# A change to a kernel

A Trainium2 kernel in raw Bass. Each change is traced through the code before it is run; then its result is given, and at the end why.

## The inputs

From the reference program:

~~~python
D_MODEL = 1024
BATCH = 1
SEQ = 512
DEPTH = 1
DEC_BATCH = 8
DEC_SEQ = 8
PAST_LEN = 2048
PAGE_SIZE = 128
HEAD_DIM = 64
SCALE = HEAD_DIM ** -0.5
BLOCK = 128
STEPS = 128
POOL_WINDOWS = (2, 4, 8, 16)
POOL_GROUPS = len(POOL_WINDOWS)
POOL_CH = 128
POOL_WIDTH = POOL_GROUPS * POOL_CH
POOL_OUT = D_MODEL // POOL_GROUPS
POOL_STATE = max(POOL_WINDOWS) - 1
DIL_GROUPS = ((STEPS * 1, 1), (STEPS * 4, 4), (STEPS * 16, 16))
N_DIL = len(DIL_GROUPS)
DIL_HEADS = 4
DIL_WIDTH = N_DIL * DIL_HEADS * HEAD_DIM
DIL_OUT = DIL_HEADS * HEAD_DIM
SWA_WINDOW = STEPS
SWA_HEADS = 8
SWA_KV_HEADS = 2
SWA_GROUP = SWA_HEADS // SWA_KV_HEADS
N_BUCKETS = 32
MAX_DISTANCE = 2048
N_ATTN_HEADS = N_DIL * DIL_HEADS + SWA_HEADS
N_EXPERTS = 64
TOP_K = 8
EXPERT_FF = 256
SHARED_FF = 256
ROUTED_SCALE = 2.5
MOE_BLOCK = 128
EPS = 1e-6
IN_WIDTH = sum(IN_SPLITS)
kernel_name = 'hybrid_pool_dilated_swa_moe_step'
~~~

The reference program's inputs, by name, type and shape:

~~~text
x_prompt: float32 [1, 512, 1024]
x_sample: float32 [8, 8, 1024]
cache_b1: float32 [1, 8, 128, 2, 4, 64]
cache_b2: float32 [1, 8, 512, 2, 4, 64]
cache_b3: float32 [1, 8, 2048, 2, 4, 64]
cache_c: float32 [1, 8, 128, 2, 2, 64]
state_pool: float32 [1, 8, 15, 512]
c_prompt: float32 [1, 1024]
c_sample: float32 [8, 1024]
rel_bias: float32 [32, 20]
w_ada: float32 [1, 1024, 6144]
b_ada: float32 [1, 6144]
g_pre_mix: float32 [1, 1024]
g_post_mix: float32 [1, 1024]
g_pre_ffn: float32 [1, 1024]
g_post_ffn: float32 [1, 1024]
w_in: float32 [1, 1024, 6656]
pool_w: float32 [1, 4, 128, 256]
pool_scale: float32 [1, 1024]
w_b_up: float32 [1, 256, 1024]
w_c_up: float32 [1, 512, 1024]
sinks: float32 [1, 8]
w_out: float32 [1, 1024, 1024]
w_router: float32 [1, 1024, 64]
router_bias: float32 [1, 64]
we_gate: float32 [1, 64, 1024, 256]
we_up: float32 [1, 64, 1024, 256]
we_down: float32 [1, 64, 256, 1024]
ws_gate: float32 [1, 1024, 256]
ws_up: float32 [1, 1024, 256]
ws_down: float32 [1, 256, 1024]
~~~

## The kernel

This version passes the check below. Parts that the changes do not touch are left out, as marked.

~~~python
from contextlib import ExitStack
import numpy as np
import concourse.bass as bass
from concourse import mybir
F32 = mybir.dt.float32
I32 = mybir.dt.int32
U32 = mybir.dt.uint32
ACT = mybir.ActivationFunctionType
ALU = mybir.AluOpType
AX = mybir.AxisListType.X
P = 128
D = 1024
KD = D // P
SEQ = 512
NB, NT = 8, 8
NS = NB * NT
TOK = SEQ + NS
PT_ = SEQ // P
TILES = PT_ + 1
HD = 64
SCALE = HD ** -0.5
POOLW = (2, 4, 8, 16)
PSTATE = 15
GATE0 = 3584
NE, TOPK, FF = 64, 8, 256
RSCALE = 2.5
EPS = 1e-6
MASK = -1e30
NBLK = (TOK * TOPK + NE * (P - 1)) // P // 2 * 2 + 2
CACHE = (128, 512, 2048)
BINS = 33
GW = 384
NK = 136
SK = P + NS
def parts(t):
    return P if t < PT_ else NS
def toks(t):
    return slice(t * P, t * P + parts(t))
def plan():
    fills = []
    ring = {"set": list(range(8)), "n": 0}
    def fill(key, who, bank=None):
        if bank is None:
            bank = ring["set"][ring["n"] % len(ring["set"])]
            ring["n"] += 1
        fills.append((key, who, bank))
# ... lines 47 to 121 left out
    for m in range(KD):
        for h in range(2):
            for what in ("ga", "gb", "gc"):
                fill((what, m, h), "A")
            for what in ("oa", "ob", "oc"):
                fill((what, m, h), "D")
    def routed(t):
        fill(("h2T", t, 0), "A")
        fill(("h2T", t, 1), "D")
        fill(("rt", t), "A")
    def shared_down(t):
        fill(("saT", t), "A")
        fill(("sy", t, 0), "A")
        fill(("sy", t, 1), "A")
# ... lines 136 to 156 left out
UNITS = ([(k, t, p) for k in (1, 2) for t in range(4) for p in range(2)]
         + [(0, t, p) for t in range(4) for p in range(2)]
         + [("C", t, p) for t in range(4) for p in range(4)])
LAGT, LAGO = 2, 3
NKF = 54
COMBINE_AT = 27
def heads(unit):
    kind, _, p = unit
    return [2 * p, 2 * p + 1] if kind == "C" else [p, p + 2]
def key_blocks(unit):
    kind, t, _ = unit
    if kind in (1, 2):
        return [(t, 0)]
    return ([(t - 1, 0)] if t else []) + [(t, P)]
def head_cols(unit):
    return P if unit[0] in (1, 2) else 2 * P
def after_unit(u):
    if u < 0 or u >= len(UNITS):
        return []
    out = []
    kind, t, p = UNITS[u]
    if kind == "C" and p == 3:
        out.append(("ocT", t))
    if u == COMBINE_AT + 3:
        out += [("bT", t) for t in range(PT_)]
    return out
def key_fills():
    blocks = [("C", b, 0, 0) for b in range(NB)]
    blocks += [(0, b, 0, p) for b in range(NB) for p in range(2)]
    blocks += [(1, b, r, p) for b in range(NB) for r in range(4) for p in range(2)]
    blocks += [(2, b, r, p) for b in range(NB) for r in range(8) for p in range(2)]
    return [blocks[4 * n:4 * n + 4] for n in range(NKF)]
def loads():
# ... lines 190 to 192 left out
    for kv in "KV":
        for key in [("c0", 0), ("c1", 0), ("c1", 1)] + [("c2", q) for q in range(4)]:
            out.append(((kv,) + key, n % 4))
            n += 1
    out.append((("wc",), 0))
    for m in range(KD):
        out.append((("gate", m), 1 + m % 3))
    out += [(("wout", 0), 0), (("wout", 1), 1), (("wsgu",), 2), (("wsd",), 3)]
    return out
SLOT = 4096
A_HT = 4 * SLOT
A_QT = A_HT + KD * TOK
A_KT = A_QT + 10 * TOK
A_KTM = A_KT + 7 * TOK
A_VTM = A_KTM + TILES * 896
A_ZT = A_VTM + TILES * 896
A_BT = A_ZT + 4 * TOK
A_OCT = A_BT + 2 * TOK
A_SC = A_OCT + 4 * TOK
ARENA = 52480
UE = 16 + SEQ + NB * (PSTATE + NT)
def consts():
    def bucket(d):
        n = np.asarray(d, np.int64)
        log = np.log(np.maximum(n, 1) / 16) / np.log(2048 / 16)
        return np.where(n < 16, n, np.minimum(16 + (log * 16).astype(np.int64), 31))
# ... lines 219 to 254 left out
def build(nc, x_prompt, x_sample, cache_b1, cache_b2, cache_b3, cache_c, state_pool, c_prompt, c_sample,
# ... lines 256 to 259 left out
    PLAN = plan()
    INDEX = {key: n for n, (key, _, _) in enumerate(PLAN)}
    RANK = {}
    for n, (key, who, _) in enumerate(PLAN):
        RANK[key] = sum(1 for k in PLAN[:n] if k[1] == who)
    LOADS = loads()
    KEYS = key_fills()
    caches = (cache_b1, cache_b2, cache_b3)
    outs_p, outs_s = (b1_p, b2_p, b3_p), (b1_s, b2_s, b3_s)
    with ExitStack() as ctx:
        def sem(name):
            return ctx.enter_context(nc.semaphore(name))
        def sb(name, shape, dt=F32):
            return ctx.enter_context(nc.sbuf_tensor(name, shape, dt))
        arena = sb("arena", [P, ARENA])
        def at(off, *dims):
            n = int(np.prod(dims))
            v = arena[:, off:off + n]
            if len(dims) == 2:
                v = v.rearrange("p (a b) -> p a b", b=dims[1])
            if len(dims) == 3:
                v = v.rearrange("p (a b c) -> p a b c", b=dims[1], c=dims[2])
            return v
# ... lines 283 to 302 left out
        psb = [ctx.enter_context(nc.psum_tensor(f"bank{n}", [P, 512], F32))[:, :] for n in range(8)]
# ... lines 304 to 307 left out
        toep = nc.dram_tensor("toep", [20, P, GW], F32, kind="Internal").ap()
        sbias = nc.dram_tensor("sbias", [20, NT, NK], F32, kind="Internal").ap()
        mods = nc.dram_tensor("mods", [9, 6, D], F32, kind="Internal").ap()
        fold = nc.dram_tensor("fold", [2, SEQ, 264], F32, kind="Internal").ap()
        h2rows = nc.dram_tensor("h2rows", [TOK, D], F32, kind="Internal").ap()
        yacc = nc.dram_tensor("yacc", [TOK + P, D], F32, kind="Internal").ap()
        slot = [at(n * SLOT, SLOT) for n in range(4)]
# ... lines 315 to 363 left out
        gsig = at(A_KTM, 6, 288)
        msum = at(A_KTM + 6 * 288, 4, 288)
        A_H2 = 24576
        A_W1 = A_QT
        h2T = at(A_HT, KD, TOK)
        mixed = at(A_H2 + 4608, TILES, D)
        ysh = mixed
        x1 = at(A_H2 + 9728, TILES, D)
        A_M = A_H2 + 14848
# ... lines 373 to 376 left out
        A_R = A_M + 9 * D
# ... lines 378 to 384 left out
        starts = at(A_R + 1408, 4, NE)
        top8 = at(A_R + 1664, TILES, TOPK)
        idxf = at(A_R + 1704, TILES, TOPK)
        rowk = at(A_R + 1744, TILES, TOPK)
        slotf = at(A_R + 1784, TILES, TOPK)
        blkf = at(A_R + 1824, TILES, TOPK)
        rowi = arena[:, A_R + 1864:A_R + 1904].bitcast(U32)
        sloti = arena[:, A_R + 1904:A_R + 1944].bitcast(I32)
        idxu = arena[:, A_R + 1944:A_R + 1984].bitcast(U32)
        rowtok = arena[:, A_R + 1984:A_R + 1984 + NBLK + 2].bitcast(U32)
        bexpf = at(A_R + 2104, 8)
        topm = [at(A_W1 + 6144 + 512 * t, TOPK, NE) for t in range(PT_)] + [at(7168, TOPK, NE)]
        prod = at(A_M + 2560, TOPK * NE)
        ohslot = at(A_M + 3072, TOPK, P)
        ohblk = at(A_M + 4096, 2, TOPK * NBLK)
        sgat = at(6144, 3, 256)
        saT = at(6912, 2, P)
        wexp = [at(n * A_W1, 6144) for n in range(2)]
        xg = at(A_M, 2, D)
        xT = at(A_M + 2048, 2, D)
        act3 = at(A_M + 4096, 6, FF)
        aT = at(A_M + 5632, 2, FF)
        yb = at(A_M + 6144, 2, D)
        g2mod = at(8 * D, 2, D)
# ... lines 409 to 441 left out
        wgu_in = [sem("wgu_in0"), sem("wgu_in1")]
        wd_in = [sem("wd_in0"), sem("wd_in1")]
# ... lines 444 to 446 left out
        t_done, xt_act, xt_dve, gu_done, e_ready, a_ready, at_done, at_ready, d_done, y_act, y_dve = (
            sem(n) for n in ("t_done", "xt_act", "xt_dve", "gu_done", "e_ready", "a_ready", "at_done",
                             "at_ready", "d_done", "y_act", "y_dve"))
# ... lines 450 to 453 left out
        def wait_fill(eng, key):
            eng.wait_ge(fills_done, INDEX[key] + 1)
            return psb[PLAN[INDEX[key]][2]]
        def wait_emptied(eng, key):
            eng.wait_ge(emptied[PLAN[INDEX[key]][1]], RANK[key] + 1)
        def bank_for(pe, key):
            n = INDEX[key]
            bank = PLAN[n][2]
            for m in range(n - 1, -1, -1):
                if PLAN[m][2] == bank:
                    wait_emptied(pe, PLAN[m][0])
                    break
            return psb[bank]
        def slot_of(key):
            return next(s for k, s in LOADS if k == key)
        def pieces(key):
            n = {"ada": 1, "in": 1, "wc": 1, "gate": 3, "wout": 1, "wsgu": 2, "wsd": 2}.get(key[0])
            if n is None:
                n = {"c0": 2, "c1": 4, "c2": 2}[key[1]]
            return n
        def slot_total(key):
            s = slot_of(key)
            total = 0
            for k, q in LOADS:
                if q == s:
                    total += 16 * pieces(k)
                if k == key:
                    return total
        def wait_load(eng, key):
            eng.wait_ge(slot_in[slot_of(key)], slot_total(key))
            return slot[slot_of(key)]
        LAST = {("ada", g): ("ada", g) for g in range(12)}
# ... lines 486 to 496 left out
        VORD = [("c0", 0), ("c1", 0), ("c1", 1), ("c2", 0), ("c2", 1), ("c2", 2), ("c2", 3)]
        COPY_AT = [("k", 0, 0), ("k", 2, 0), ("v", 0, 0), ("v", 2, 0), ("S", 4), ("S", 16), ("ga", 1, 0), ("ga", 4, 0)]
        U_OUTS = 2
        COPIES = 5 * NB
        KV_OUTS = 2 * (4 * 2 + 2 + 4)
# ... lines 502 to 507 left out
        blocki = at(A_R + 2240, 3, P).bitcast(I32)
# ... lines 509 to 511 left out
        def _(sp):
            def load(key):
                s = slot_of(key)
                before = None
# ... lines 516 to 603 left out
            def sample_rows(q):
                return bass.AP(tensor=mods.tensor, offset=(6 + q) * D, ap=[[6 * D, NB], [0, NT], [1, D]])
            def spread(to, rows, done):
                for n, q in enumerate(rows):
                    sp.dma_start(to[:, 2 * n, :], mods[0:1, q, :].broadcast_to([P, D])).then_inc(done, 16)
                    sp.dma_start(to[0:NS, 2 * n + 1, :], sample_rows(q)).then_inc(done, 16)
# ... lines 610 to 682 left out
            for key in kload[3:]:
                load(key)
            for key, _ in LOADS:
                if key[0] == "V":
                    load(key)
            sp.wait_ge(fills_done, INDEX[("SnC",)] + 1)
            sp.dma_start(wb, w_b_up[0].rearrange("(k p) n -> p k n", p=P)).then_inc(merge_in, 16)
            sp.dma_start(pw, pool_w[0].rearrange("g c o -> c g o")).then_inc(merge_in, 16)
            for m in range(3):
                load(("gate", m))
            load(("wc",))
            sp.dma_start(x1[:, 0:PT_, :], x_prompt[0].rearrange("(t p) d -> p t d", p=P)).then_inc(xres_in, 16)
            sp.dma_start(x1[0:NS, PT_, :], x_sample.rearrange("b t d -> (b t) d")).then_inc(xres_in, 16)
            for m in range(3, KD):
                load(("gate", m))
            load(("wout", 1))
            load(("wsd",))
            load(("wout", 0))
            sp.wait_ge(mix_ready, 2 * KD)
            sp.wait_ge(mods_out, 32)
            spread(gmod, (2,), gmod_in)
            spread(modf, (4, 3), modf_in)
            sp.dma_start(const2, const[:, P:3 * P].rearrange("p (a b) -> p a b", b=P)).then_inc(moe_in, 16)
            sp.dma_start(rbias, router_bias.broadcast_to([P, NE])).then_inc(moe_in, 16)
            load(("wsgu",))
            for t in range(TILES):
                n = parts(t)
# ... lines 710 to 713 left out
            def expert_weights(j, e, done):
                if done is not None:
                    sp.wait_ge(gu_done, done)
                sp.dma_start(wexp[j][:, 0:2048],
                             we_gate[0, e].rearrange("a (p k) n -> p (a k n)", k=KD)).then_inc(wgu_in[j], 16)
                sp.dma_start(wexp[j][:, 2048:4096],
                             we_up[0, e].rearrange("a (p k) n -> p (a k n)", k=KD)).then_inc(wgu_in[j], 16)
                if done is not None:
                    sp.wait_ge(d_done, done)
                sp.dma_start(wexp[j][:, 4096:6144],
                             we_down[0, e].rearrange("a (p k) n -> p (a k n)", k=2)).then_inc(wd_in[j], 16)
            for j in range(2):
                expert_weights(j, slice(j, j + 1), None)
# ... lines 727 to 735 left out
            n_pairs = sp.value_load(pairs[0:1, 0:1], min_val=1, max_val=NBLK // 2)
            sp.wait_ge(d_done, 2 * n_pairs + 2)
            sp.dma_start(g2mod[:, 0, :], mods[0:1, 5, :].broadcast_to([P, D])).then_inc(g2_in, 16)
            sp.dma_start(g2mod[0:NS, 1, :], sample_rows(5)).then_inc(g2_in, 16)
# ... lines 740 to 755 left out
        def _(pool):
            steps = [0]
            def link(ins):
                steps[0] += 1
                ins.then_inc(pool_step, 1)
                pool.wait_ge(pool_step, steps[0])
# ... lines 762 to 829 left out
            with pool.Fori(0, n_pairs) as i:
                for j in range(2):
                    pool.wait_ge(t_done, 2 * i + j + 3)
                    pool.tensor_copy(icol[:, j:j + 1], rowtok[:, bass.ds(2 * i + j + 2, 1)]).then_inc(icol_ready, 1)
                    pool.wait_ge(icol_ready, 2 * i + j + 3)
                    pool.sem_inc(gather_ticks, 1)
# ... lines 836 to 838 left out
                for j in range(2):
                    pool.tensor_copy(scol[:, j:j + 1], addrow[:, bass.ds(2 * i + j, 1)]).then_inc(cols_ready, 1)
                    pool.tensor_copy(wcol[:, j:j + 1], wtab[:, bass.ds(2 * i + j, 1)]).then_inc(cols_ready, 1)
                pool.wait_ge(cols_ready, 4 * i + 4)
                for j in range(2):
# ... lines 844 to 851 left out
        def _(act):
            steps = [0]
            def link(ins):
                steps[0] += 1
                ins.then_inc(act_step, 1)
                act.wait_ge(act_step, steps[0])
            def empty(key, out, pick=lambda b: b):
                bank = wait_fill(act, key)
                act.activation(out, pick(bank), ACT.Copy).then_inc(emptied["A"], 1)
            act.wait_ge(crow_in, 32)
            act.activation(crow[0:9, D:2 * D], crow[0:9, 0:D], ACT.Exp, scale=-1.0).then_inc(c_exp, 1)
            act.wait_ge(x_in, 32)
            act.wait_ge(ubuf_ready, 1)
# ... lines 865 to 876 left out
            for t in range(TILES + 1):
                if t < TILES:
# ... lines 879 to 881 left out
                    act.activation(hbuf[0:r, t % 2, :], xall[0:r, t, :], ACT.Copy,
                                   scale=stat[0:r, 0, t:t + 1]).then_inc(xn_ready, 1)
                if t >= 1:
                    u = t - 1
# ... lines 886 to 921 left out
            for s in range(len(UNITS) + LAGO):
# ... lines 923 to 942 left out
                if s - LAGO == COMBINE_AT:
                    act.wait_ge(cm_ready, 1)
                    act.activation(cmb[:, 1:4, :], cmb[:, 1:4, :], ACT.Exp).then_inc(ce_ready, 1)
                for key in after_unit(s - LAGO):
                    if key[0] == "ocT":
# ... lines 948 to 978 left out
            for m in range(KD):
                for h in range(2):
                    n = 2 * m + h
                    for j, what in enumerate(("ga", "gb", "gc")):
# ... lines 983 to 985 left out
                        act.activation(gsig[:, 3 * h + j, :], bank[:, 0:288], ACT.Exp,
                                       scale=-1.0).then_inc(emptied["A"], 1)
            def norm_tile(n, t, src):
                r = parts(t)
                k = 2 * t + n
                act.wait_ge(ssq_ready, TILES + k - 1)
                act.activation(junk2[0:r, :], src[0:r, t, :], ACT.Square,
                               accum_out=stat[0:r, n, t:t + 1]).then_inc(ssq_ready, 1)
                act.wait_ge(ms_ready, k + 1)
                act.activation(stat[0:r, n, t:t + 1], stat[0:r, n, t:t + 1], ACT.Sqrt).then_inc(root_ready, 1)
            def routed(t):
                r = parts(t)
                empty(("h2T", t, 0), h2T[:, 0:4, toks(t)],
                      lambda b: b[:, 0:4 * r].rearrange("p (k n) -> p k n", k=4))
                bank = wait_fill(act, ("rt", t))
                act.activation(scores[0:r, t, :], bank[0:r, 0:NE], ACT.Exp, scale=-1.0).then_inc(emptied["A"], 1)
            for t in range(TILES):
                r = parts(t)
                empty(("mix", t, 0), mixed[0:r, t, 0:512], lambda b: b[0:r, :])
                wait_emptied(act, ("mix", t, 0))
                wait_emptied(act, ("mix", t, 1))
                norm_tile(1, t, mixed)
                act.wait_ge(x1_ready, t + 1)
                norm_tile(2, t, x1)
                act.wait_ge(rn_ready, 2 * t + 3)
                if t >= 2:
                    wait_fill(act, ("h2T", t - 2, 1))
                    act.wait_ge(h2_out, 16 * (t - 1))
                act.activation(hbuf2[0:r, t % 2, :], x1[0:r, t, :], ACT.Copy,
                               scale=stat[0:r, 2, t:t + 1]).then_inc(xn_ready, 1)
                if t >= 2:
                    routed(t - 2)
            def shared_rest(t):
                r = parts(t)
                empty(("saT", t), saT[:, :, 0:r], lambda b: b[:, 0:2 * r].rearrange("p (k n) -> p k n", k=2))
                for h in range(2):
                    empty(("sy", t, h), ysh[0:r, t, 512 * h:512 * h + 512], lambda b: b[0:r, :])
            def shared_in(t):
                r = parts(t)
                bank = wait_fill(act, ("sgu", t))
                if t >= 1:
                    act.wait_ge(sact_ready, t)
                act.activation(sgat[0:r, 0, :], bank[0:r, 0:FF], ACT.Exp, scale=-1.0)
                act.activation(sgat[0:r, 1, :], bank[0:r, 0:FF], ACT.Copy)
                act.activation(sgat[0:r, 2, :], bank[0:r, FF:2 * FF], ACT.Copy).then_inc(emptied["A"], 1)
            routed(TILES - 2)
            shared_in(0)
            routed(TILES - 1)
            for t in range(1, TILES):
                shared_in(t)
                shared_rest(t - 1)
            shared_rest(TILES - 1)
            act.wait_ge(tables_ready, 1)
            n_pairs = act.value_load(pairs[0:1, 0:1], min_val=1, max_val=NBLK // 2)
            with act.Fori(0, n_pairs) as i:
                for j in range(2):
                    act.wait_ge(t_done, 2 * i + j + 3)
                    act.activation(xT[:, j, 0:512], psb[2 * j][:, :], ACT.Copy).then_inc(xt_act, 1)
                for j in range(2):
                    act.wait_ge(gu_done, 2 * i + j + 3)
                    act.activation(act3[:, 3 * j, :], psb[4 + j][:, 0:FF], ACT.Exp, scale=-1.0).then_inc(e_ready, 1)
                for j in range(2):
                    act.wait_ge(at_done, 2 * i + j + 1)
                    act.activation(aT[:, j, :], psb[j][:, 0:2 * P], ACT.Copy).then_inc(at_ready, 1)
                    act.wait_ge(added, 2 * i + j + 1)
                    act.wait_ge(d_done, 2 * i + j + 3)
                    act.wait_ge(cols_ready, 4 * i + 2 * j + 2)
                    act.activation(yb[:, j, 0:512], psb[6 if j == 0 else 2][:, :], ACT.Copy,
                                   scale=wcol[:, j:j + 1]).then_inc(y_act, 1)
            for t in range(TILES):
                r = parts(t)
                act.wait_ge(f_in[t], 16)
                act.activation(junk2[0:r, :], ysh[0:r, t, :], ACT.Square,
# ... lines 1059 to 1062 left out
        def _(dve):
            steps = [0]
            def link(ins):
                steps[0] += 1
                ins.then_inc(dve_step, 1)
                dve.wait_ge(dve_step, steps[0])
            def empty(key, out, pick=lambda b: b):
                bank = wait_fill(dve, key)
                dve.tensor_copy(out, pick(bank)).then_inc(emptied["D"], 1)
# ... lines 1072 to 1082 left out
            def ada_group(g):
                bank = wait_fill(dve, ("ada", g))
                v = ada[0:9, 512 * g:512 * g + 512]
                dve.tensor_tensor(v, bank[0:9, :], v, ALU.add).then_inc(emptied["D"], 1)
            def ada_row(q, gain, plus, mark):
                v = ada[0:9, q * D:(q + 1) * D]
                wait_emptied(dve, ("ada", 2 * q + 1))
                ins = dve.scalar_tensor_tensor(v, v, plus, gains[0:9, gain * D:(gain + 1) * D], ALU.add, ALU.mult)
                if mark:
                    ins.then_inc(mods_rows, 1)
            def norm_root(st, sums, roots):
                dve.wait_ge(ssq_ready, sums)
                dve.tensor_scalar(st, st, 1.0 / D, EPS, ALU.mult, ALU.add).then_inc(ms_ready, 1)
                dve.wait_ge(root_ready, roots)
                dve.reciprocal(st, st).then_inc(rn_ready, 1)
                dve.wait_ge(rn_ready, roots)
# ... lines 1099 to 1135 left out
                dve.tensor_copy(us[:, c, :, PSTATE:], new.rearrange("p (b t) -> p b t", b=NB)).then_inc(emptied["D"], 1)
# ... lines 1137 to 1155 left out
                dve.tensor_copy(vTM[:, t, 768:896], bank[:, 128:256]).then_inc(emptied["D"], 1)
# ... lines 1157 to 1218 left out
                    def view(x):
                        return x.rearrange("p (h c) -> p h c", h=2)[:, :, lo:]
# ... lines 1221 to 1321 left out
                    dve.tensor_tensor(msum[:, 1, :], bank[:, 0:288], gs[:, 1, :], ALU.mult).then_inc(emptied["D"], 1)
                    bank = wait_fill(dve, ("oc", m, h))
                    dve.tensor_tensor(msum[:, 2, :], bank[:, 0:288], gs[:, 2, :], ALU.mult).then_inc(emptied["D"], 1)
                    wait_emptied(dve, ("oc", m, h))
                    link(dve.tensor_tensor(msum[:, 3, :], msum[:, 0, :], msum[:, 1, :], ALU.add))
                    dve.tensor_tensor(mixT[:, m, 288 * h:288 * h + 288], msum[:, 3, :], msum[:, 2, :],
                                      ALU.add).then_inc(mix_ready, 1)
            iota = const2[:, 1, :]
            def routed(t):
                r = parts(t)
                empty(("h2T", t, 1), h2T[:, 4:8, toks(t)],
                      lambda b: b[:, 0:4 * r].rearrange("p (k n) -> p k n", k=4))
                if t == 0:
                    dve.wait_ge(moe_in, 32)
                    dve.memset(ones, 1.0)
                sc, se = scores[0:r, t, :], sel[0:r, t, :]
                wait_emptied(dve, ("rt", t))
                link(dve.tensor_scalar(sc, sc, 1.0, None, ALU.add))
                link(dve.reciprocal(sc, sc))
                link(dve.tensor_tensor(se, sc, rbias[0:r, :], ALU.add))
                link(dve.max(top8[0:r, t, :], se))
                link(dve.max_index(idxu[0:r, TOPK * t:TOPK * t + TOPK], top8[0:r, t, :], se))
                link(dve.tensor_copy(idxf[0:r, t, :], idxu[0:r, TOPK * t:TOPK * t + TOPK]))
                tm = topm[t][0:r]
                link(dve.tensor_tensor(tm, iota[0:r, 0:NE].unsqueeze(1).broadcast_to([r, TOPK, NE]),
                                       idxf[0:r, t, :].unsqueeze(2).broadcast_to([r, TOPK, NE]), ALU.is_equal))
                dve.tensor_reduce(maskt[0:r, t, :], tm.rearrange("p k e -> p e k"), AX, ALU.add).then_inc(masks_ready, 1)
            for t in range(TILES):
                r, s = parts(t), t // PT_
                empty(("mix", t, 1), mixed[0:r, t, 512:1024], lambda b: b[0:r, :])
                norm_root(stat[0:r, 1, t:t + 1], TILES + 2 * t + 1, 2 * t + 2)
                if t == 0:
                    dve.wait_ge(gmod_in, 16 * 2)
                    dve.wait_ge(xres_in, 32)
# ... lines 1356 to 1366 left out
            def shared_act(t):
                r = parts(t)
                wait_emptied(dve, ("sgu", t))
                e, g, u = (sgat[0:r, n, :] for n in range(3))
                link(dve.tensor_scalar(e, e, 1.0, None, ALU.add))
                link(dve.reciprocal(e, e))
                link(dve.tensor_tensor(g, g, e, ALU.mult))
                if t >= 1:
                    wait_fill(dve, ("saT", t - 1))
                dve.tensor_tensor(sact[0:r, :], g, u, ALU.mult).then_inc(sact_ready, 1)
            routed(TILES - 2)
            shared_act(0)
            routed(TILES - 1)
            shared_act(1)
            total, nblk, ends, r0 = (starts[:, n, :] for n in range(4))
# ... lines 1382 to 1392 left out
                dve.tensor_tensor(sel[0:r, t, :], bank[0:r, 0:NE], r0[0:r, :], ALU.add).then_inc(emptied["D"], 1)
# ... lines 1394 to 1447 left out
            dve.tensor_copy(addrow, addf).then_inc(emptied["D"], 1)
# ... lines 1449 to 1453 left out
            with dve.Fori(0, n_pairs) as i:
                for j in range(2):
                    dve.wait_ge(t_done, 2 * i + j + 3)
                    dve.tensor_copy(xT[:, j, 512:1024], psb[2 * j + 1][:, :]).then_inc(xt_dve, 1)
                for j in range(2):
                    e, g, a = (act3[:, 3 * j + n, :] for n in range(3))
                    dve.wait_ge(e_ready, 2 * i + j + 1)
                    dve.tensor_scalar(e, e, 1.0, None, ALU.add).then_inc(dve_loop, 1)
                    dve.wait_ge(dve_loop, 6 * i + 3 * j + 1)
                    dve.reciprocal(e, e).then_inc(dve_loop, 1)
                    dve.wait_ge(dve_loop, 6 * i + 3 * j + 2)
                    dve.tensor_tensor(g, psb[4 + j][:, 0:FF], e, ALU.mult).then_inc(dve_loop, 1)
                    dve.wait_ge(dve_loop, 6 * i + 3 * j + 3)
                    dve.tensor_tensor(a, psb[4 + j][:, FF:2 * FF], g, ALU.mult).then_inc(a_ready, 1)
                for j in range(2):
                    dve.wait_ge(added, 2 * i + j + 1)
                    dve.wait_ge(d_done, 2 * i + j + 3)
                    dve.wait_ge(cols_ready, 4 * i + 2 * j + 2)
                    dve.tensor_scalar(yb[:, j, 512:1024], psb[7 if j == 0 else 3][:, :], wcol[:, j:j + 1], None,
# ... lines 1473 to 1486 left out
        def _(pe):
            def close(ins):
                ins.then_inc(fills_done, 1)
            def mm(out, lhsT, rhs, first, last):
                return pe.matmul(out, lhsT, rhs, start=first, stop=last)
            pe.wait_ge(consts_in, 48)
# ... lines 1493 to 1497 left out
            def ada_group(g):
                bank = bank_for(pe, ("ada", g))
                w = wait_load(pe, ("ada", g))
                if g == 0:
                    wait_emptied(pe, ("cT",))
                for k in range(KD):
                    ins = mm(bank[0:9, :], cT[:, k, :], w[:, 512 * k:512 * k + 512], k == 0, k == KD - 1)
                close(ins)
            def transposed_rows(key, t, src):
                r = parts(t)
                for h in range(2):
                    bank = bank_for(pe, (key, t, h))
                    for k in range(4):
                        ins = pe.transpose(bank[:, k * r:(k + 1) * r], src[0:r, 4 * h + k:D:KD], ident[0:r, 0:r])
                    close(ins)
# ... lines 1513 to 1536 left out
            def by_channel(key, w, col):
                for h in range(2):
                    bank = bank_for(pe, key + (h,))
                    for k in range(KD):
                        ins = mm(bank[:, 0:288], w[:, 512 * k + col:512 * k + col + P],
                                 hT[:, k, 288 * h:288 * h + 288], k == 0, k == KD - 1)
                    close(ins)
            def by_token(key, w, col, t, folded):
                bank = bank_for(pe, key)
                r = parts(t)
                for k in range(KD):
                    x = hT[:, k, t:SEQ:4] if folded and t < PT_ else hT[:, k, toks(t)]
                    ins = mm(bank[0:r, 0:256], x, w[:, 512 * k + col:512 * k + col + 256], k == 0, k == KD - 1)
                close(ins)
# ... lines 1551 to 1671 left out
            def cached(kv, kind, b, r, p):
                if kind == "C":
                    return slot[slot_of((kv, "c0", 0))][:, 128 * b:128 * b + 128]
                if kind == 0:
                    c = 1024 + 256 * b + 128 * p
                    return slot[slot_of((kv, "c0", 0))][:, c:c + 128]
                if kind == 1:
                    c = 1024 * (b % 4) + 256 * r + 128 * p
                    return slot[slot_of((kv, "c1", b // 4))][:, c:c + 128]
                c = 2048 * (b % 2) + 256 * r + 128 * p
                return slot[slot_of((kv, "c2", b // 2))][:, c:c + 128]
            def load_of(kv, kind, b):
                return (kv, "c0", 0) if kind in ("C", 0) else (kv, "c1", b // 4) if kind == 1 else (kv, "c2", b // 2)
            def row_cols(x, kind, b, r):
                if kind == "C":
                    return x[:, 64 * b:64 * b + 64]
                v = x.rearrange("p (b h t) -> p b h t", b=NB, h=2)[:, b]
                if kind == 0:
                    return x[:, 16 * b:16 * b + 16]
                if kind == 1:
                    return v[:, :, r::4]
                return v[:, :, r]
# ... lines 1694 to 1778 left out
            for m in range(KD):
                wg = wait_load(pe, ("gate", m))
                for h in range(2):
                    cols = slice(288 * h, 288 * h + 288)
# ... lines 1783 to 1796 left out
                    for c in range(2):
                        ins = mm(bank[:, 0:288], wb[:, c, m * P:(m + 1) * P], bT[:, c, cols], c == 0, c == 1)
                    close(ins)
                    wait_load(pe, ("wc",))
                    bank = bank_for(pe, ("oc", m, h))
                    for c in range(4):
                        ins = mm(bank[:, 0:288], wc[:, D * c + m * P:D * c + (m + 1) * P], ocT[:, c, cols], c == 0, c == 3)
                    close(ins)
            w = wait_load(pe, ("wsd",))
            wr = w[:, 2048:2048 + KD * NE]
            def routed(t):
                pe.wait_ge(h_ready, TILES + t + 1)
                transposed_rows("h2T", t, hbuf2[:, t % 2, :])
                r = parts(t)
                bank = bank_for(pe, ("rt", t))
                for h in range(2):
                    wait_emptied(pe, ("h2T", t, h))
                for k in range(KD):
                    ins = mm(bank[0:r, 0:NE], h2T[:, k, toks(t)], wr[:, NE * k:NE * (k + 1)], k == 0, k == KD - 1)
                close(ins)
            for t in range(TILES):
                r = parts(t)
                for h in range(2):
                    wo = wait_load(pe, ("wout", h))
                    bank = bank_for(pe, ("mix", t, h))
                    for m in range(KD):
# ... lines 1823 to 1829 left out
            def shared_down(t):
# ... lines 1831 to 1836 left out
                for h in range(2):
                    bank = bank_for(pe, ("sy", t, h))
                    wait_emptied(pe, ("saT", t))
                    for k in range(2):
                        c = D * k + 512 * h
                        ins = mm(bank[0:r, :], saT[:, k, 0:r], w[:, c:c + 512], k == 0, k == 1)
                    close(ins)
            def shared_in(t):
                r = parts(t)
                wait_load(pe, ("wsgu",))
                bank = bank_for(pe, ("sgu", t))
                for k in range(KD):
                    ins = mm(bank[0:r, :], h2T[:, k, toks(t)], wgu[:, k], k == 0, k == KD - 1)
                close(ins)
# ... lines 1851 to 1893 left out
            for n in range(3):
                ins = mm(bank[0:1, n * P:(n + 1) * P], bexpf[:, 3 + n:4 + n], ident[:, :], True, True)
            close(ins)
            pe.wait_ge(tables_ready, 1)
            wait_emptied(pe, ("sy", TILES - 1, 1))
            n_pairs = pe.value_load(pairs[0:1, 0:1], min_val=1, max_val=NBLK // 2)
            pe.sem_inc(wgu_in[1], 32)
            pe.sem_inc(wd_in[1], 16)
            pe.sem_inc(t_done, 2)
            pe.sem_inc(gu_done, 2)
            pe.sem_inc(d_done, 2)
            pe.sem_inc(y_act, 1)
            pe.sem_inc(y_dve, 1)
            with pe.Fori(0, n_pairs) as i:
                for j in range(2):
                    if j == 1:
                        pe.wait_ge(y_act, 2 * i + 1)
                        pe.wait_ge(y_dve, 2 * i + 1)
                    pe.wait_ge(xg_in[j], 16 * i + 16)
                    for k in range(KD):
                        ins = pe.transpose(psb[2 * j + k // 4][:, P * (k % 4):P * (k % 4 + 1)], xg[:, j, k:D:KD],
                                           ident[:, :])
                    ins.then_inc(t_done, 1)
                due = [[pe.value_load(blocki[0:1, n, bass.ds(2 * i + j, 1)], min_val=1, max_val=NE // 2 + 1)
                        for n in range(2)] for j in range(2)]
                side = [pe.value_load(blocki[0:1, 2, bass.ds(2 * i + j, 1)], min_val=0, max_val=1) for j in range(2)]
                weights = [arena[:, bass.ds(A_W1 * side[j], 6144)] for j in range(2)]
                for j in range(2):
                    pe.wait_ge(xt_act, 2 * i + j + 1)
                    pe.wait_ge(xt_dve, 2 * i + j + 1)
                    for n in range(2):
                        pe.wait_ge(wgu_in[n], 32 * due[j][n])
                    wv = weights[j][:, 0:4096].rearrange("p (j k n) -> p k j n", j=2, k=KD)
                    for k in range(KD):
                        ins = mm(psb[4 + j][:, :], xT[:, j, P * k:P * (k + 1)], wv[:, k], k == 0, k == KD - 1)
                    ins.then_inc(gu_done, 1)
                for j in range(2):
                    pe.wait_ge(a_ready, 2 * i + j + 1)
                    for k in range(2):
                        ins = pe.transpose(psb[j][:, k * P:(k + 1) * P], act3[:, 3 * j + 2, k:FF:2], ident[:, :])
                    ins.then_inc(at_done, 1)
                    pe.wait_ge(at_ready, 2 * i + j + 1)
                    for n in range(2):
                        pe.wait_ge(wd_in[n], 16 * due[j][n])
                    for h in range(2):
                        to = psb[(6 if j == 0 else 2) + h]
                        for k in range(2):
                            c = 4096 + D * k + 512 * h
                            ins = mm(to[:, :], aT[:, j, k * P:(k + 1) * P], weights[j][:, c:c + 512], k == 0, k == 1)
                    ins.then_inc(d_done, 1)
_INS = ['x_prompt', 'x_sample', 'cache_b1', 'cache_b2', 'cache_b3', 'cache_c', 'state_pool', 'c_prompt',
        'c_sample', 'rel_bias', 'w_ada', 'b_ada', 'g_pre_mix', 'g_post_mix', 'g_pre_ffn', 'g_post_ffn',
        'w_in', 'pool_w', 'pool_scale', 'w_b_up', 'w_c_up', 'sinks', 'w_out', 'w_router', 'router_bias',
        'we_gate', 'we_up', 'we_down', 'ws_gate', 'ws_up', 'ws_down']
_OUTS = ([(1, SEQ, D), (NB, NT, D)]
         + [(1, 1, min(n, SEQ), 2, 4, HD) for n in CACHE] + [(1, 1, P, 2, 2, HD), (1, 1, PSTATE, 512)]
         + [(1, NB, n, 2, 4, HD) for n in CACHE] + [(1, NB, P, 2, 2, HD), (1, NB, PSTATE, 512)])
def kernel(**inputs):
# ... lines 1952 to 1957 left out
    for name, a in named:
        arrays["in_" + name] = a
        args.append(nc.dram_tensor("in_" + name, a.shape, mybir.dt.from_np(a.dtype), kind="ExternalInput").ap())
    for i, shape in enumerate(_OUTS):
        args.append(nc.dram_tensor(f"out_{i}", shape, F32, kind="ExternalOutput").ap())
# ... lines 1963 to 1966 left out
~~~

## The check

Each version is built for the chip and then run in the instruction-level simulator with its race detector on. The run must end, and the outputs must be finite and agree with the reference within bounds. A version can fail by a data race, a semaphore race, a deadlock, NaN or inf, wrong values, a read of memory that it has not written, or a refusal by the build. The simulator fills memory that was never written with NaN and refuses most reads of bytes that still belong to an earlier tile.

## Change 1, to the kernel above

~~~diff
--- before.py
+++ after.py
@@ -194,10 +194,9 @@
         for key in [("c0", 0), ("c1", 0), ("c1", 1)] + [("c2", q) for q in range(4)]:
             out.append(((kv,) + key, n % 4))
             n += 1
-    out.append((("wc",), 0))
-    for m in range(KD):
-        out.append((("gate", m), 1 + m % 3))
-    out += [(("wout", 0), 0), (("wout", 1), 1), (("wsgu",), 2), (("wsd",), 3)]
+    out.append((("wc",), 1))
+    out += [(("gate", m), (2, 3, 0, 2, 3, 0, 2, 0)[m]) for m in range(KD)]
+    out += [(("wout", 0), 3), (("wout", 1), 2), (("wsd",), 0), (("wsgu",), 1)]
     return out
 SLOT = 4096
 A_HT = 4 * SLOT
@@ -364,6 +363,7 @@
         gsig = at(A_KTM, 6, 288)
         msum = at(A_KTM + 6 * 288, 4, 288)
         A_H2 = 24576
+        A_W0 = 2 * SLOT
         A_W1 = A_QT
         h2T = at(A_HT, KD, TOK)
         mixed = at(A_H2 + 4608, TILES, D)
@@ -393,13 +393,13 @@
         idxu = arena[:, A_R + 1944:A_R + 1984].bitcast(U32)
         rowtok = arena[:, A_R + 1984:A_R + 1984 + NBLK + 2].bitcast(U32)
         bexpf = at(A_R + 2104, 8)
-        topm = [at(A_W1 + 6144 + 512 * t, TOPK, NE) for t in range(PT_)] + [at(7168, TOPK, NE)]
+        topm = [at(A_W1 + 6144 + 512 * t, TOPK, NE) for t in range(PT_)] + [at(A_W0 + 7168, TOPK, NE)]
         prod = at(A_M + 2560, TOPK * NE)
         ohslot = at(A_M + 3072, TOPK, P)
         ohblk = at(A_M + 4096, 2, TOPK * NBLK)
-        sgat = at(6144, 3, 256)
-        saT = at(6912, 2, P)
-        wexp = [at(n * A_W1, 6144) for n in range(2)]
+        sgat = at(A_W0 + 6144, 3, 256)
+        saT = at(A_W0 + 6912, 2, P)
+        wexp = [at(n, 6144) for n in (A_W0, A_W1)]
         xg = at(A_M, 2, D)
         xT = at(A_M + 2048, 2, D)
         act3 = at(A_M + 4096, 6, FF)
@@ -688,16 +688,17 @@
             sp.wait_ge(fills_done, INDEX[("SnC",)] + 1)
             sp.dma_start(wb, w_b_up[0].rearrange("(k p) n -> p k n", p=P)).then_inc(merge_in, 16)
             sp.dma_start(pw, pool_w[0].rearrange("g c o -> c g o")).then_inc(merge_in, 16)
+            load(("wc",))
             for m in range(3):
                 load(("gate", m))
-            load(("wc",))
             sp.dma_start(x1[:, 0:PT_, :], x_prompt[0].rearrange("(t p) d -> p t d", p=P)).then_inc(xres_in, 16)
             sp.dma_start(x1[0:NS, PT_, :], x_sample.rearrange("b t d -> (b t) d")).then_inc(xres_in, 16)
-            for m in range(3, KD):
+            for m in range(3, KD - 1):
                 load(("gate", m))
+            load(("wout", 0))
+            load(("gate", KD - 1))
             load(("wout", 1))
             load(("wsd",))
-            load(("wout", 0))
             sp.wait_ge(mix_ready, 2 * KD)
             sp.wait_ge(mods_out, 32)
             spread(gmod, (2,), gmod_in)
@@ -993,10 +994,12 @@
                                accum_out=stat[0:r, n, t:t + 1]).then_inc(ssq_ready, 1)
                 act.wait_ge(ms_ready, k + 1)
                 act.activation(stat[0:r, n, t:t + 1], stat[0:r, n, t:t + 1], ACT.Sqrt).then_inc(root_ready, 1)
-            def routed(t):
+            def rows_in(t):
                 r = parts(t)
                 empty(("h2T", t, 0), h2T[:, 0:4, toks(t)],
                       lambda b: b[:, 0:4 * r].rearrange("p (k n) -> p k n", k=4))
+            def routed(t):
+                r = parts(t)
                 bank = wait_fill(act, ("rt", t))
                 act.activation(scores[0:r, t, :], bank[0:r, 0:NE], ACT.Exp, scale=-1.0).then_inc(emptied["A"], 1)
             for t in range(TILES):
@@ -1005,6 +1008,8 @@
                 wait_emptied(act, ("mix", t, 0))
                 wait_emptied(act, ("mix", t, 1))
                 norm_tile(1, t, mixed)
+                if t >= 2:
+                    rows_in(t - 2)
                 act.wait_ge(x1_ready, t + 1)
                 norm_tile(2, t, x1)
                 act.wait_ge(rn_ready, 2 * t + 3)
@@ -1028,8 +1033,10 @@
                 act.activation(sgat[0:r, 0, :], bank[0:r, 0:FF], ACT.Exp, scale=-1.0)
                 act.activation(sgat[0:r, 1, :], bank[0:r, 0:FF], ACT.Copy)
                 act.activation(sgat[0:r, 2, :], bank[0:r, FF:2 * FF], ACT.Copy).then_inc(emptied["A"], 1)
+            rows_in(TILES - 2)
             routed(TILES - 2)
             shared_in(0)
+            rows_in(TILES - 1)
             routed(TILES - 1)
             for t in range(1, TILES):
                 shared_in(t)
@@ -1038,20 +1045,35 @@
             act.wait_ge(tables_ready, 1)
             n_pairs = act.value_load(pairs[0:1, 0:1], min_val=1, max_val=NBLK // 2)
             with act.Fori(0, n_pairs) as i:
+                dues = []
                 for j in range(2):
+                    due = [act.value_load(blocki[0:1, n, bass.ds(2 * i + j, 1)], min_val=1, max_val=NE // 2 + 1)
+                           for n in range(2)]
+                    for n in range(2):
+                        act.wait_ge(wgu_in[n], 32 * due[n])
+                    dues.append(due)
                     act.wait_ge(t_done, 2 * i + j + 3)
                     act.activation(xT[:, j, 0:512], psb[2 * j][:, :], ACT.Copy).then_inc(xt_act, 1)
-                for j in range(2):
-                    act.wait_ge(gu_done, 2 * i + j + 3)
-                    act.activation(act3[:, 3 * j, :], psb[4 + j][:, 0:FF], ACT.Exp, scale=-1.0).then_inc(e_ready, 1)
-                for j in range(2):
+                def turned(j):
+                    for n in range(2):
+                        act.wait_ge(wd_in[n], 16 * dues[j][n])
                     act.wait_ge(at_done, 2 * i + j + 1)
                     act.activation(aT[:, j, :], psb[j][:, 0:2 * P], ACT.Copy).then_inc(at_ready, 1)
+                def result(j):
                     act.wait_ge(added, 2 * i + j + 1)
                     act.wait_ge(d_done, 2 * i + j + 3)
                     act.wait_ge(cols_ready, 4 * i + 2 * j + 2)
                     act.activation(yb[:, j, 0:512], psb[6 if j == 0 else 2][:, :], ACT.Copy,
                                    scale=wcol[:, j:j + 1]).then_inc(y_act, 1)
+                def exps(j):
+                    act.wait_ge(gu_done, 2 * i + j + 3)
+                    act.activation(act3[:, 3 * j, :], psb[4 + j][:, 0:FF], ACT.Exp, scale=-1.0).then_inc(e_ready, 1)
+                exps(0)
+                turned(0)
+                exps(1)
+                turned(1)
+                result(0)
+                result(1)
             for t in range(TILES):
                 r = parts(t)
                 act.wait_ge(f_in[t], 16)
@@ -1327,10 +1349,12 @@
                     dve.tensor_tensor(mixT[:, m, 288 * h:288 * h + 288], msum[:, 3, :], msum[:, 2, :],
                                       ALU.add).then_inc(mix_ready, 1)
             iota = const2[:, 1, :]
-            def routed(t):
+            def rows_in(t):
                 r = parts(t)
                 empty(("h2T", t, 1), h2T[:, 4:8, toks(t)],
                       lambda b: b[:, 0:4 * r].rearrange("p (k n) -> p k n", k=4))
+            def routed(t):
+                r = parts(t)
                 if t == 0:
                     dve.wait_ge(moe_in, 32)
                     dve.memset(ones, 1.0)
@@ -1349,6 +1373,8 @@
             for t in range(TILES):
                 r, s = parts(t), t // PT_
                 empty(("mix", t, 1), mixed[0:r, t, 512:1024], lambda b: b[0:r, :])
+                if t >= 2:
+                    rows_in(t - 2)
                 norm_root(stat[0:r, 1, t:t + 1], TILES + 2 * t + 1, 2 * t + 2)
                 if t == 0:
                     dve.wait_ge(gmod_in, 16 * 2)
@@ -1374,7 +1400,9 @@
                 if t >= 1:
                     wait_fill(dve, ("saT", t - 1))
                 dve.tensor_tensor(sact[0:r, :], g, u, ALU.mult).then_inc(sact_ready, 1)
+            rows_in(TILES - 2)
             routed(TILES - 2)
+            rows_in(TILES - 1)
             shared_act(0)
             routed(TILES - 1)
             shared_act(1)
@@ -1802,7 +1830,7 @@
                     for c in range(4):
                         ins = mm(bank[:, 0:288], wc[:, D * c + m * P:D * c + (m + 1) * P], ocT[:, c, cols], c == 0, c == 3)
                     close(ins)
-            w = wait_load(pe, ("wsd",))
+            w = slot[slot_of(("wsd",))]
             wr = w[:, 2048:2048 + KD * NE]
             def routed(t):
                 pe.wait_ge(h_ready, TILES + t + 1)
@@ -1811,6 +1839,7 @@
                 bank = bank_for(pe, ("rt", t))
                 for h in range(2):
                     wait_emptied(pe, ("h2T", t, h))
+                wait_load(pe, ("wsd",))
                 for k in range(KD):
                     ins = mm(bank[0:r, 0:NE], h2T[:, k, toks(t)], wr[:, NE * k:NE * (k + 1)], k == 0, k == KD - 1)
                 close(ins)
@@ -1905,6 +1934,8 @@
             pe.sem_inc(y_act, 1)
             pe.sem_inc(y_dve, 1)
             with pe.Fori(0, n_pairs) as i:
+                side = [pe.value_load(blocki[0:1, 2, bass.ds(2 * i + j, 1)], min_val=0, max_val=1) for j in range(2)]
+                weights = [arena[:, bass.ds((A_W1 - A_W0) * side[j] + A_W0, 6144)] for j in range(2)]
                 for j in range(2):
                     if j == 1:
                         pe.wait_ge(y_act, 2 * i + 1)
@@ -1914,33 +1945,34 @@
                         ins = pe.transpose(psb[2 * j + k // 4][:, P * (k % 4):P * (k % 4 + 1)], xg[:, j, k:D:KD],
                                            ident[:, :])
                     ins.then_inc(t_done, 1)
-                due = [[pe.value_load(blocki[0:1, n, bass.ds(2 * i + j, 1)], min_val=1, max_val=NE // 2 + 1)
-                        for n in range(2)] for j in range(2)]
-                side = [pe.value_load(blocki[0:1, 2, bass.ds(2 * i + j, 1)], min_val=0, max_val=1) for j in range(2)]
-                weights = [arena[:, bass.ds(A_W1 * side[j], 6144)] for j in range(2)]
-                for j in range(2):
+                def gate_up(j, ks):
                     pe.wait_ge(xt_act, 2 * i + j + 1)
                     pe.wait_ge(xt_dve, 2 * i + j + 1)
-                    for n in range(2):
-                        pe.wait_ge(wgu_in[n], 32 * due[j][n])
                     wv = weights[j][:, 0:4096].rearrange("p (j k n) -> p k j n", j=2, k=KD)
-                    for k in range(KD):
+                    for k in ks:
                         ins = mm(psb[4 + j][:, :], xT[:, j, P * k:P * (k + 1)], wv[:, k], k == 0, k == KD - 1)
-                    ins.then_inc(gu_done, 1)
-                for j in range(2):
+                    return ins
+                def turn(j):
                     pe.wait_ge(a_ready, 2 * i + j + 1)
                     for k in range(2):
                         ins = pe.transpose(psb[j][:, k * P:(k + 1) * P], act3[:, 3 * j + 2, k:FF:2], ident[:, :])
                     ins.then_inc(at_done, 1)
+                def down(j, h):
                     pe.wait_ge(at_ready, 2 * i + j + 1)
-                    for n in range(2):
-                        pe.wait_ge(wd_in[n], 16 * due[j][n])
-                    for h in range(2):
-                        to = psb[(6 if j == 0 else 2) + h]
-                        for k in range(2):
-                            c = 4096 + D * k + 512 * h
-                            ins = mm(to[:, :], aT[:, j, k * P:(k + 1) * P], weights[j][:, c:c + 512], k == 0, k == 1)
-                    ins.then_inc(d_done, 1)
+                    to = psb[(6 if j == 0 else 2) + h]
+                    for k in range(2):
+                        c = 4096 + D * k + 512 * h
+                        ins = mm(to[:, :], aT[:, j, k * P:(k + 1) * P], weights[j][:, c:c + 512], k == 0, k == 1)
+                    return ins
+                gate_up(0, range(KD)).then_inc(gu_done, 1)
+                gate_up(1, range(KD // 2))
+                turn(0)
+                gate_up(1, range(KD // 2, KD)).then_inc(gu_done, 1)
+                down(0, 0)
+                turn(1)
+                down(0, 1).then_inc(d_done, 1)
+                down(1, 0)
+                down(1, 1).then_inc(d_done, 1)
 _INS = ['x_prompt', 'x_sample', 'cache_b1', 'cache_b2', 'cache_b3', 'cache_c', 'state_pool', 'c_prompt',
         'c_sample', 'rel_bias', 'w_ada', 'b_ada', 'g_pre_mix', 'g_post_mix', 'g_pre_ffn', 'g_post_ffn',
         'w_in', 'pool_w', 'pool_scale', 'w_b_up', 'w_c_up', 'sinks', 'w_out', 'w_router', 'router_bias',
~~~

### Trace

1. Hunks in order.
 - `loads`: `wc` to slot 1, gates to slots 2,3,0,2,3,0,2,0, `wout0` to 3, `wout1` to 2, `wsd` to 0, `wsgu` to 1.
 - `A_W0 = 8192`: moves `wexp[0]`, `sgat`, `saT` and `topm[4]`.
 - SP: load order of `wc`, gates, `wout`, `wsd`.
 - ACT and DVE: `routed` split into `rows_in` and `routed`, with `rows_in` earlier.
 - ACT expert loop: loads `due`, takes over the waits on `wgu_in` and `wd_in`, and is reordered.
 - PE: `wsd` wait moved into `routed`; `side` loaded earlier; `due` waits removed; expert matmuls interleaved over banks 0 to 7.

2. Do slot totals agree with issue order? Slot 0 lists gates 2, 5, 7, `wsd`. Slot 1 lists `wc`, `wsgu`. Slot 2 lists gates 0, 3, 6, `wout1`. Slot 3 lists gates 1, 4, `wout0`. SP issues `wc`, g0, g1, g2, g3 to g6, `wout0`, g7, `wout1`, `wsd`, and later `wsgu`. Each slot sees its listed order. Gate 7 needs gate 5 consumed, and `wsd` needs gate 7 consumed. PE needs neither `wsd` nor `wout` to finish gate 7, so no cycle forms. The body of `load` after its first lines and the views `wc` and `wgu` are left out, so whether they follow `slot_of` is not visible.

3. Who overlaps the new addresses? `wexp[0]` is 8192..14336, `sgat` 14336..15104, `saT` 15104..15360, `topm[4]` 15360..15872. All lie in slots 2 and 3, which now hold `wout1` and `wout0`. The old places lay in slots 0 and 1, which then held `wout0` and `wout1`, so the same kind of last reader (the mix matmuls) stands in front. `sgat` is written after fill `("sgu", t)`, and sgu fills follow mix fills as far as the printed ACT order shows. `wsd` in 0..4096 and `wsgu` in 4096..8192 are clear of these buffers.

4. `g2mod` is 8192..10240 and now overlaps `wexp[0]`, a new neighbour. SP runs `sp.wait_ge(d_done, 2 * n_pairs + 2)` first. The preset is 2 and each pair adds 2, so every down matmul is complete. Weight DMAs are ordered before those matmuls when the last `due` counts cover them: DMA, ACT wait, `xt_act` or `at_ready`, PE, `d_done`. The SP expert loop is left out, so a trailing unused load cannot be judged. The visible chain closes it.

5. Does `rows_in` keep the emptying ranks? ACT at t=2 empties mix(2,0), h2T(0,0), rt(0), as before. After the loop it empties h2T(3), rt(3), sgu(0), h2T(4), rt(4), the same sequence. On DVE `rows_in(4)` moves before `shared_act(0)`, which increments no `emptied`, so the rank order stands. Can it block? h2T(4,1) needs `h_ready` from the finished tile loop; ACT's `shared_in(0)` has no `sact_ready` wait. It cannot block. On tile 2, h2T(0) needs `hbuf2` of tile 0, already written.

6. `wsd` wait: `w = slot[...]` takes only the address, and `wait_load(pe, ("wsd",))` precedes the first `wr` matmul. Later `w` users on PE follow it. Closed.

7. Expert loop, i=0, for deadlock. PE does T0, T1, gate_up(0) giving `gu_done` 3, half of gate_up(1), then turn(0) on `a_ready` 1. ACT exps(0) needs 3, and DVE gives `a_ready` 1. ACT turned(0) needs `at_done` 1 and gives `at_ready` 1. PE finishes gate_up(1) (`gu_done` 4), does down(0,0), then turn(1) on `a_ready` 2, fed by exps(1). Then down(0,1) gives `d_done` 3. turned(1) gives `at_ready` 2, down(1) gives `d_done` 4, and result(0), result(1) follow. No cycle, and a middle or last trip adds only constants. A load for j=1 gated on j=0's `gu_done` is still served, since gate_up(0) needs only `xt_act` 1 and `xt_dve` 1. A `wd` load gated on j=0's `d_done` is served too, since down(0,1) does not need turned(1).

8. Banks: gate_up(1) writes bank 5 while ACT and DVE read bank 4. turn(0) writes bank 0 after its `xT` copy, through `xt_act`. turn(1) writes bank 1 after `xt_dve` 1. down(0) uses 6 and 7; down(1) uses 2 and 3, whose copies PE awaited in gate_up(1). Splitting bank 5's accumulation is safe, since turn(0) clears written-bits only in bank 0; the Trainium skill's PSUM page confines the clearing to the bank written. For the next trip `y_act` and `y_dve` ≥ 3 cover both results. Closed.

9. Data order for weights: PE's removed waits are replaced by ACT's. The `wgu_in` wait precedes the `xT` copy that raises `xt_act`; the `wd_in` wait precedes the `aT` copy that raises `at_ready`. PE waits for each before reading. The bytes are covered.

10. Who increments `wgu_in[1]`? There are two sources: expert DMAs to side 1, 16 each in twos, and `pe.sem_inc(wgu_in[1], 32)`. In the old code the only printed waiter was PE, and its own increment came earlier in its program, so a wait for 32 was always met by that known 32. Now ACT executes `act.wait_ge(wgu_in[n], 32 * due[n])` as the first action after the value loads.

11. Is PE's increment ordered before that ACT wait? ACT has waited `tables_ready` and read `pairs`; PE increments only after its own `tables_ready` and `wait_emptied`. No wait on ACT names anything raised after the increment: `act.wait_ge(t_done, 3)` comes after the `wgu_in` waits. For the first block, expert 0, due is 1 on both sides if the preset makes side 1 count one ahead (`max_val=NE // 2 + 1` agrees). ACT then waits for 32 on `wgu_in[1]`. Expert 1's two DMAs, issued before the loop, can bring 32 by themselves, or PE's 32 can, or a mixture. Different increments can meet the same wait.

12. Is it harmless in value? Yes: the side 1 bytes are not needed at due 1, and at due 2 all 64 are needed. The check, however, counts a wait that different increments can meet as a fault. Does `wd_in[1]` suffer too? Its first ACT wait follows exps(0), which waited `gu_done` 3, raised by PE after its increments, so PE's increment is ordered. Only `wgu_in[1]` is exposed, in trip 0.

13. Other presets: `t_done`, `gu_done` and `d_done` are raised by PE alone. `y_act` and `y_dve` are awaited by PE after its own preset, and the first foreign increment follows a later `d_done`. These close. The moved `side` loads of `blocki` rest on `tables_ready`, as does `pairs`; its writer is left out.

14. Weighing: addresses, slot totals, ranks, banks and loop order hold in the printed lines. The remaining fault is the semaphore ambiguity on `wgu_in[1]` at ACT's first wait, present on any schedule because no edge orders it. It would be met at the start of the expert loop. The doubt is whether the detector flags a mixture whose final total is harmless. The forecast is a semaphore race.

Verdict before the run: it fails with a semaphore race (chance of passing: 36 in 100).

### Result

The version failed with a semaphore race.

~~~text
SemaphoreRace: Activation (I-1598) waits for semaphore $172 wgu_in1 >= 32, which can be met by SP (I-360) (incremented it to 16), SP (I-361) (incremented it to 32) and also by PE (I-6934) (incremented it to 64): on hardware the wait may pass after either.
~~~

## Trying a fix

Step 11 found it: Activation's I-1598 can reach 32 on `wgu_in1` through SP's I-360 and I-361 (16, 32) or PE's I-6934 (64). PE's preset needs an edge after those SP increments; `wd_in[1]`'s preset gets the same edge against its own 16.

~~~diff
--- before.py
+++ after.py
@@ -1927,5 +1927,7 @@
             wait_emptied(pe, ("sy", TILES - 1, 1))
             n_pairs = pe.value_load(pairs[0:1, 0:1], min_val=1, max_val=NBLK // 2)
+            pe.wait_ge(wgu_in[1], 32)
             pe.sem_inc(wgu_in[1], 32)
+            pe.wait_ge(wd_in[1], 16)
             pe.sem_inc(wd_in[1], 16)
             pe.sem_inc(t_done, 2)
~~~

PE's presets now follow expert 1's three weight loads, so ACT's waits for 32 and 16 count SP alone, and PE's increments come after those counted. Totals stay unchanged. Those loads pass `done=None`, so they wait for no expert block and a deadlock is unlikely. PE may now idle for expert 1's weights before the first trip. A second fault in left-out loop lines remains the main risk. Chance of passing: 85 in 100.

The patched version passed the check.

The run confirms that ordering PE's presets after expert 1's loads ends the race, though not on a chip. It orders more than the kernel before the change did: PE's first trip can no longer start before those loads have landed. "PE's preset needs an edge after those SP increments" is too strong, since the rule below also allows an edge after ACT's wait. The `wd_in[1]` hunk was not tested alone; `gu_done` already puts that preset before ACT's wait, so the hunk may not have been needed.

## Why change 1 failed

For a wait for at least a count that increments ordered before it do not already meet, an increment that could meet it in place of one that it counted must be ordered after the wait or after the increments that it counted; this is the rule of the check. Before the change PE both raised the offset and waited, so its own program had already put 32 there. After it ACT waited, and PE's increment was ordered neither after that wait nor after SP's two increments. A chip would likely not be harmed: side 1's bytes appear not to be needed at that first wait.

The trace in hindsight. The forecast was right, by the right cause: steps 10 and 11 decided it. The result settles step 14's doubt, since the detector does flag an ambiguity whose total appears harmless. Step 12's words on the check are too broad: in the patched version SP and PE still both raise `wgu_in[1]`, but in order, and it passes. Step 12's edge through `gu_done` for `wd_in[1]` holds in the printed order, and without the added wait SP's 16 there is ordered after neither the preset nor ACT's wait. Step 2 (`load`, slot views), step 4 (SP's expert loop), step 11's due of 1 and step 13 (`blocki`'s writer) rested on left-out lines; the patched version's pass shows only that the check found no fault there.

To carry over. When a wait moves to another engine, check whether an offset increment on the same semaphore was ordered only by the old engine's program, and whether another source can reach the awaited value without it while the offset is ordered neither after that source's increments nor after the wait.
